# A change to a kernel

A Trainium2 kernel in raw Bass. Each change is traced through the code before it is run; then its result is given, and at the end why.

## The inputs

From the reference program:

~~~python
D_MODEL = 1024
BATCH = 1
SEQ = 1024
DEPTH = 2
DEC_BATCH = 1
DEC_SEQ = 32
PAST_LEN = 2048
CHUNK = 64
HEAD_DIM = 64
A_HEADS = 6
A_KV_HEADS = 2
A_GROUP = A_HEADS // A_KV_HEADS
WINDOW = 128
A_PAST_CHUNKS = WINDOW // CHUNK
B_HEADS = 5
B_PAST_CHUNKS = 8
B_REACH = B_PAST_CHUNKS * CHUNK
B_MAX_REL = 256
B_REL_SIZE = B_MAX_REL + CHUNK
C_HEADS = 5
C_QBLOCK = 128
FORGET_BIAS = 3.0
T5_BUCKETS = 32
T5_MAX_DIST = 128
D_FF = 4 * D_MODEL
ALPHA = (2 * DEPTH) ** 0.25
BETA = (8 * DEPTH) ** -0.25
LN_EPS = 1e-5
RMS_EPS = 1e-6
A_Q_W = A_HEADS * HEAD_DIM
A_KV_W = A_KV_HEADS * HEAD_DIM
B_W = B_HEADS * HEAD_DIM
C_W = C_HEADS * HEAD_DIM
IN_SIZES = (A_Q_W, A_KV_W, A_KV_W, B_W, B_W, B_W, C_W, C_W, C_W, C_HEADS)
IN_W = sum(IN_SIZES)
IN_SPLITS = tuple(sum(IN_SIZES[: i + 1]) for i in range(len(IN_SIZES) - 1))
kernel_name = "hybrid_streaming_encoder_step"
_drawn_inputs = setup_inputs
def setup_inputs(seed: int = 0) -> dict:
    key = jax.random.key(seed)
    ks = jax.random.split(key, 32)
    f32 = jnp.float32
    def nrm(k, shape, s=1.0):
        return s * jax.random.normal(k, shape, f32)
    la = min(WINDOW, PAST_LEN)
    lb = min(B_REACH, PAST_LEN)
    return {
        "x_prompt": nrm(ks[0], (BATCH, SEQ, D_MODEL)),
        "x_sample": nrm(ks[1], (DEC_BATCH, DEC_SEQ, D_MODEL)),
        "cache_a_k": nrm(ks[2], (DEPTH, DEC_BATCH, la, A_KV_HEADS, HEAD_DIM)),
        "cache_a_v": nrm(ks[3], (DEPTH, DEC_BATCH, la, A_KV_HEADS, HEAD_DIM)),
        "cache_b_k": nrm(ks[4], (DEPTH, DEC_BATCH, lb, B_HEADS, HEAD_DIM)),
        "cache_b_v": nrm(ks[5], (DEPTH, DEC_BATCH, lb, B_HEADS, HEAD_DIM)),
        "cache_c_k": nrm(ks[6], (DEPTH, DEC_BATCH, PAST_LEN, C_HEADS, HEAD_DIM)),
        "cache_c_v": nrm(ks[7], (DEPTH, DEC_BATCH, PAST_LEN, C_HEADS, HEAD_DIM)),
        "cache_c_lf": jax.nn.log_sigmoid(nrm(ks[8], (DEPTH, DEC_BATCH, PAST_LEN, C_HEADS)) + FORGET_BIAS),
        "c_prompt": nrm(ks[9], (BATCH, D_MODEL)),
        "c_sample": nrm(ks[10], (DEC_BATCH, D_MODEL)),
        "w_ada": nrm(ks[11], (DEPTH, D_MODEL, 6 * D_MODEL), D_MODEL ** -0.5),
        "b_ada": nrm(ks[12], (DEPTH, 6 * D_MODEL), 0.02),
        "w_in": nrm(ks[13], (DEPTH, D_MODEL, IN_W), D_MODEL ** -0.5),
        "a_sink": nrm(ks[14], (DEPTH, A_HEADS), 0.5),
        "t5_table": nrm(ks[15], (T5_BUCKETS, A_HEADS), 0.5),
        "b_rel": nrm(ks[16], (DEPTH, B_HEADS, B_REL_SIZE), 0.5),
        "b_f": FORGET_BIAS + nrm(ks[17], (DEPTH, C_HEADS), 0.5),
        "g_out": 1.0 + nrm(ks[18], (DEPTH, D_MODEL), 0.05),
        "w_out": nrm(ks[19], (DEPTH, D_MODEL, D_MODEL), BETA * D_MODEL ** -0.5),
        "ln1_g": 1.0 + nrm(ks[20], (DEPTH, D_MODEL), 0.05),
        "ln1_b": nrm(ks[21], (DEPTH, D_MODEL), 0.02),
        "w1": nrm(ks[22], (DEPTH, D_MODEL, D_FF), D_MODEL ** -0.5),
        "w2": nrm(ks[23], (DEPTH, D_FF, D_MODEL), BETA * D_FF ** -0.5),
        "ln2_g": 1.0 + nrm(ks[24], (DEPTH, D_MODEL), 0.05),
        "ln2_b": nrm(ks[25], (DEPTH, D_MODEL), 0.02),
    }
def setup_inputs(seed=0):
    import zlib
    import numpy as np
    out = dict(_drawn_inputs(seed))
    spreads = {}
    factors = {'cache_c_lf': 4.447, 'a_sink': 8.0, 'g_out': 3.925}
    for name, (base, spread) in spreads.items():
        noise = np.random.default_rng([zlib.crc32(name.encode()), seed]).standard_normal(out[name].shape)
        drawn = base * np.exp(spread * noise) if base else spread * noise
        out[name] = jnp.asarray(drawn.astype(out[name].dtype))
    for name, factor in factors.items():
        out[name] = (out[name] * factor).astype(out[name].dtype)
    return out
~~~

## The kernel

This version passes the check below. Parts that the changes do not touch are left out, as marked.

~~~python
import math
from contextlib import ExitStack
import numpy as np
import concourse.bass as bass
from concourse import mybir
F32 = mybir.dt.float32
F32R = mybir.dt.float32r
ALU = mybir.AluOpType
ACT = mybir.ActivationFunctionType
AX_X = mybir.AxisListType.X
P = 128
D = 1024
KT = D // P
DEPTH = 2
SEQ, DEC = 1024, 32
PAST = 2048
T = SEQ + DEC
NPT = SEQ // P
NTT = NPT + 1
NB = 352
HD = 64
AH, AKV, BH, CH = 6, 2, 5, 5
# ... lines 23 to 25 left out
QSCALE = HD ** -0.5
MASKED = -1.0e30
# ... lines 28 to 35 stand in the diff
R_STEPS, G_STEPS = 3, 11
CW = 2048
# ... lines 38 to 41 left out
VW = KT * VC
FROWS, CROWS = NTT * 5, PAST // P * 5
EXT_A, EXT_B = 2 * P + 127, 5 * P + 127
def rows_of(t):
    return P if t < NPT else DEC
def build(nc, io):
# ... lines 48 to 55 left out
    scr_a = nc.dram_tensor("scr_bias_a", [AH, P * EXT_A], F32, kind="Internal").ap()
    scr_b = nc.dram_tensor("scr_bias_b", [DEPTH * BH, P * EXT_B], F32, kind="Internal").ap()
# ... lines 58 to 65 left out
    def at(name, off, shape, dt=F32):
        assert sbase + off + size(shape) <= limit, (name, sbase + off + size(shape), limit)
        return nc.alloc_sbuf_tensor_at(name, shape, dt, offset=sbase + off)
    with ExitStack() as ctx:
        def sem(name):
            return ctx.enter_context(nc.semaphore(name))
# ... lines 72 to 76 left out
        ident = keep("ident", [P, P])
# ... lines 78 to 84 left out
        mods = keep("mods", [P, 48, 2])
# ... lines 86 to 100 left out
        W0 = pos[0]
        WB = 4 * VW
        raw = [at(f"w_raw{s}", W0 + s * WB, [P, VW]) for s in range(2)]
        w_hi = [at(f"w_hi{s}", W0 + (2 + s) * WB, [P, VW], F32R) for s in range(2)]
        w_lo = [at(f"w_lo{s}", W0 + (4 + s) * WB, [P, VW], F32R) for s in range(2)]
# ... lines 106 to 113 stand in the diff
        ada_b = [at(f"w_ada_b{s}", Q0 + 16640 + s * 4096, [P, D]) for s in range(2)]
        ada_prod = [at(f"ada_products{s}", Q0 + 24832 + s * 4096, [P, D]) for s in range(2)]
# ... lines 116 to 123 stand in the diff
        x_all = at("row_tiles", Q0 + 40960, [P, NTT, D])
        u_hi = at("u_hi", U0, [P, KT, T], F32R)
        u_lo = at("u_lo", U0 + 33792, [P, KT, T], F32R)
# ... lines 127 to 138 left out
        acc = at("acc_t", Q0 + 7168, [P, KT, T])
        ln_g = at("ln_gain", Q0 + 77824, [P, D])
# ... lines 141 to 150 stand in the diff
        exta = at("ext_a_row", W0 + 20480, [AH, EXT_A])
        onehot = at("t5_onehot", W0 + 24576, [32, EXT_A])
# ... lines 153 to 181 left out
        psum = ctx.enter_context(nc.psum_tensor("psum", [P, 8, 512], F32))
        lin = [psum[:, 0:3, 0:NB], psum[:, 3:6, 0:NB]]
        wide = [psum[:, 2 * i:2 * i + 2, :].rearrange("p a b -> p (a b)") for i in range(4)]
        tr2 = [w.rearrange("p (b c) -> p b c", c=P) for w in wide]
        all_sems = []
        def S(name):
            s = sem(name)
            all_sems.append(s)
            return s
        def load_tables(act):
            nc.scalar.preload_act_table_set("natural_log_exp_and_others")
        counts = {}
        class Own:
            def __init__(self, eng, own):
                self.eng, self.own, self.count, self.last = eng, own, counts, None
            def did(self, ins, s=None):
                s = self.own if s is None else s
                ins.then_inc(s, 1)
                self.count[id(s)] = self.count.get(id(s), 0) + 1
                self.last = (s, self.count[id(s)])
            def settle(self):
                self.eng.wait_ge(*self.last)
# ... lines 204 to 225 left out
        def sp_conditions(sp, stage, l, first=0, last=None):
# ... lines 227 to 249 left out
        raw_free, w_ready, w_used, pool_step = S("raw_free"), S("weights_split"), S("split_free"), S("pool_steps")
# ... lines 251 to 282 left out
        def pool_split(pool, n, s, hi=None, lo=None):
            c = width(n)
            hi, lo = w_hi[s] if hi is None else hi, w_lo[s] if lo is None else lo
            pool.wait_ge(raw_in[s], (n - s) * 8 + 16)
            if hi is w_hi[s]:
                pool.wait_ge(w_used, n + 1)
            pool.sem_inc(pool_turn, 1)
            pool.tensor_copy(hi[:, 0:c], raw[s][:, 0:c]).then_inc(pool_step, 1)
            pool.wait_ge(pool_step, 2 * n + 1)
            pool.tensor_tensor(lo[:, 0:c], raw[s][:, 0:c], hi[:, 0:c].bitcast(F32), ALU.subtract).then_inc(pool_step, 1)
            pool.wait_ge(pool_step, 2 * n + 2)
            pool.sem_inc(w_ready, 1)
            pool.sem_inc(raw_free, 1)
        def pool_weights(pool, first, count):
            if first < IN_CH:
                for n in range(first, first + count):
                    pool_split(pool, n, n % 2)
            else:
                pairs(pool, first, count, lambda n, s: pool_split(pool, n, s))
        def three_pass(pe, out, s, cols, a_hi, a_lo):
            n = len(cols)
            for b in range(3):
                for k, c in enumerate(cols):
                    for w, a in ((w_hi, a_hi), (w_lo, a_hi), (w_hi, a_lo)):
                        mm = pe.matmul(out[:, b, :], w[s][:, c:c + P], a[:, k, b * NB:(b + 1) * NB],
                                       start=(k == 0 and w is w_hi and a is a_hi),
                                       stop=(k == n - 1 and a is a_lo))
            return mm
        def tile_stats(own, x, t, done=None):
# ... lines 312 to 341 left out
        def turned_feed(pe, use, depth, turn_tiles=None):
# ... lines 343 to 358 left out
        def turned_project(pe, use, n, s, done):
            def depth(k):
                if k == 0:
                    pe.wait_ge(w_ready, n + 1)
                for m in range(2):
                    c = 256 * k + P * m
                    for b in range(3):
                        for w, a in ((w_hi, u_hi), (w_lo, u_hi), (w_hi, u_lo)):
                            mm = pe.matmul(lin[m][:, b, :], w[s][:, c:c + P], a[:, k, b * NB:(b + 1) * NB],
                                           start=(k == 0 and w is w_hi and a is u_hi), stop=(k == KT - 1 and a is u_lo))
                    if k == KT - 1:
                        mm.then_inc(done, 1)
            turned_feed(pe, use, depth)
        def read_turned_rows(act, use, scale, shift, between=None):
            base = (KT + 1) * use
            for k in range(KT):
                act.wait_ge(t_turned, base + k + 2)
                if k >= 1:
                    act.wait_ge(t_lo, base + k)
                if shift is None:
                    act.activation(turned[k % 2][:], wide[3], ACT.Copy, scale=scale[:, k:k + 1]).then_inc(t_read, 1)
                else:
                    act.activation(turned[k % 2][:], wide[3], ACT.Identity, bias=mods[:, shift + k, 0:1],
                                   scale=mods[:, scale + k, 0:1]).then_inc(t_read, 1)
                if between is not None:
                    between(k)
        def split_turned_rows(own, use, scale, shift):
# ... lines 386 to 403 left out
            for k in range(KT):
# ... lines 405 to 408 left out
                dve.tensor_tensor(lo, turned[k % 2][:], hi.bitcast(F32), ALU.subtract).then_inc(t_lo, 1)
        def turn(pe, dst, src, r, done):
            for k in range(KT):
                mm = pe.transpose(dst[:, k, 0:r], src[0:r, k * P:(k + 1) * P], ident[0:r, 0:r])
            mm.then_inc(done, 1)
        t_turned, t_read, t_lo = S("rows_turned"), S("turned_rows_read"), S("turned_rows_low")
        r_var, r_log, r_root, dve_step = S("rows_var"), S("rows_log"), S("rows_root"), S("dve_steps")
# ... lines 416 to 426 left out
        d_bias, d_ost = ([S(f"d_{n}{s}") for s in range(2)] for n in ("bias_loaded", "o_stored"))
        d_kb, d_qb, d_pool, d_mask, d_sc, d_lg, d_nm, d_ex, d_es = (
            S("d_keys_built"), S("d_queries_built"), S("d_pool"), S("d_masked"), S("d_scores"), S("d_logits"),
            S("d_negmax"), S("d_probs"), S("d_sink"))
        d_tr, d_hi, d_lo, d_pv, d_den, d_out = (
            S("d_turned"), S("d_probs_high"), S("d_probs_low"), S("d_attended"), S("d_inverse"), S("d_head_out"))
        d_first_hi, d_first = S("d_first_keys_high"), S("d_first_keys_low")
        d_norm, d_rounded = S("d_head_normed"), S("d_constants_rounded")
# ... lines 435 to 448 left out
                                                         S("f_x1"), S("f_second_sums"), S("f_x1_normed"))
# ... lines 450 to 457 stand in the diff
        for h in range(BH):
            heads.append(("b", h, 3 + h // 2, h % 2, 1 + h // 2, 128 + HD * h, 384 + HD * h))
# ... lines 460 to 465 left out
        def norm_rows(eng, tiles, done):
            for t in tiles:
                r = rows_of(t)
                x = x_all[0:r, t, :]
                eng.tensor_scalar(x, x, rsb[0:r, 4, t:t + 1], rsb[0:r, 3, t:t + 1], ALU.mult, ALU.add).then_inc(done, 1)
        def norm_rows_act(act, tiles, done):
            for t in tiles:
                r = rows_of(t)
                x = x_all[0:r, t, :]
                act.activation(x, x, ACT.Identity, bias=rsb[0:r, 3, t:t + 1], scale=rsb[0:r, 4, t:t + 1]).then_inc(done, 1)
        def sp_chunks(sp, l, first=0, last=None):
            for n in range(ADA_PE[l])[first:last]:
                if l == 0:
                    sp.dma_start(ada_w[n][:], io["w_ada_k"][l, n]).then_inc(ada_ch[n], 16)
                else:
                    if n >= 3:
                        sp.wait_ge(ada_mm, sum(ADA_PE[:l]) + n - 2)
                    sp.dma_start(ada_r[n % 3][:], io["w_ada_k"][l, n]).then_inc(ada_ch[n % 3], 16)
        def pe_chunks(pe, l, first, last):
            for n in range(first, last):
# ... lines 486 to 491 left out
                for m in (2 * n, 2 * n + 1):
                    for k in range(KT):
                        c0 = 256 * k + P * (m % 2)
# ... lines 495 to 759 left out
        for l in range(DEPTH):
# ... lines 761 to 1421 left out
            with nc.Block() as block:
# ... lines 1423 to 1572 left out
                def _(dve):
# ... lines 1574 to 1631 left out
                    dve.sem_inc(e_two, 1)
# ... lines 1633 to 1635 left out
                    for k in range(NI + 2):
# ... lines 1637 to 1639 left out
                            head_out(k - 2)
                        if k >= 3:
# ... lines 1642 to 1647 stand in the diff
            def figure_columns(g, n):
                return rsb[:, 4, 0:3 * NPT].rearrange("p (t g) -> p t g", g=3)[:, :, g:g + 1].broadcast_to([P, NPT, n])
            with nc.Block() as block:
                @block.sync
                def _(sp):
# ... lines 1653 to 1656 left out
                    for t in range(NTT):
                        r = rows_of(t)
                        sp.dma_start(x_all[0:r, t, :], x_rows(l, t)).then_inc(row_x[t], 16)
# ... lines 1660 to 1670 stand in the diff
                        x = x_all[:, 0:NPT, c0:c0 + HD]
                        pool.tensor_tensor(x, x, figure_columns(g, HD), ALU.mult).then_inc(f_rms, 1)
                    pool.wait_ge(t_lo, (KT + 1) + 2)
                    for j in (2, 3):
# ... lines 1675 to 1682 stand in the diff
                        for k in range(KT):
                            mm = pe.matmul(out[0:r, k * P:(k + 1) * P], mods[:, 16 + k, c:c + 1].broadcast_to([P, r]), ident[:],
# ... lines 1685 to 1708 left out
                    def first_three(k):
                        if k == 0:
                            pe.wait_ge(f_gate, 1)
                        if k % 2 == 0:
                            pe.wait_ge(w_ready, IN_CH + k // 2 + 1)
# ... lines 1714 to 1720 left out
                    for t in range(3, NTT):
                        pe.wait_ge(f_ev, NTT * USE + t - 2)
# ... lines 1723 to 1727 left out
                def _(act):
                    load_tables(act)
                    act.wait_ge(f_gp, 1)
                    act.activation(gate_p[:], wide[0], ACT.Copy).then_inc(f_gate, 1)
# ... lines 1732 to 1734 left out
                    for g, (c0, w) in enumerate(GROUPS):
                        x = x_all[0:DEC, NPT, c0:c0 + w]
# ... lines 1737 to 1743 stand in the diff
                def _(dve):
                    own = Own(dve, dve_step)
# ... lines 1746 to 1757 left out
                    for g in range(2):
                        own.did(dve.tensor_tensor(scaled_ident[g][:], ident_rows, figure_columns(g, P), ALU.mult), f_rms_bc)
# ... lines 1760 to 1865 stand in the diff
            assert numbers == list(range(numbers[0], numbers[-1] + 1))
            nc.gpsimd.sem_clear(range(numbers[0], numbers[-1] + 1))
# ... lines 1868 to 1899 left out
def t5_onehot():
    rel = np.arange(EXT_A) - 255
    half, exact = 16, 8
# ... lines 1903 to 1911 left out
def chunked(w, width):
    d, k, n = w.shape
    return w.reshape(d, k // P, P, n // width, width).transpose(0, 3, 2, 1, 4).reshape(d, n // width, P, -1)
def kernel(x_prompt, x_sample, cache_a_k, cache_a_v, cache_b_k, cache_b_v, cache_c_k, cache_c_v, cache_c_lf,
# ... lines 1916 to 1920 left out
    aq, ak, av, bq, bk, bv, cq, ck, cv, cf = np.split(w_in, np.cumsum([384, 128, 128] + [320] * 6), axis=2)
    aq = aq.reshape(DEPTH, D, 2, 3, HD).transpose(0, 1, 3, 2, 4).reshape(DEPTH, D, 384)
# ... lines 1923 to 1942 stand in the diff
        "c_t": c.reshape(2, KT, P).transpose(2, 1, 0),
# ... lines 1944 to 1954 left out
    io, ins = {}, {}
    for name, a in arrays.items():
        a = np.ascontiguousarray(a)
        ins[f"in_{name}"] = a
        io[name] = nc.dram_tensor(f"in_{name}", a.shape, mybir.dt.from_np(a.dtype), kind="ExternalInput").ap()
    for name, shape in _OUT_SHAPES.items():
        io[name] = nc.dram_tensor(f"out_{name}", shape, F32, kind="ExternalOutput").ap()
# ... lines 1962 to 1968 left out
~~~

## The check

Each version is built for the chip and then run in the instruction-level simulator with its race detector on. The run must end, and the outputs must be finite and agree with the reference within bounds. A version can fail by a data race, a semaphore race, a deadlock, NaN or inf, wrong values, a read of memory that it has not written, or a refusal by the build. The simulator fills memory that was never written with NaN and refuses most reads of bytes that still belong to an earlier tile.

## Change 1, to the kernel above

~~~diff
--- before.py
+++ after.py
@@ -28,8 +28,23 @@
 IN_CH, OUT_CH = 10, 4
 K_CH, V_CH = 3, 3
 FF = 4096
-MLP_BLK = FF // 256
-CHUNKS = IN_CH - V_CH + OUT_CH + 2 * MLP_BLK
+CHUNKS = IN_CH - V_CH + OUT_CH
+SB = 4
+HT = KT // 2
+TH = 528
+NH2 = TH // 2
+UP_ORDER = ("M7", "M1", "M2", "M4", "M6", "M5", "M3")
+DOWN_ORDER = ("M2", "M4", "M5", "M3", "M7", "M1", "M6")
+PER = len(UP_ORDER)
+STEPS = [(s, half, name) for s in range(SB) for half, names in (("up", UP_ORDER), ("down", DOWN_ORDER)) for name in names]
+NSTEP = len(STEPS)
+CHAIN_HEAD = ("M7", "M2", "M5", "M6")
+WEIGHT_OF = {"M1": ((0, 0), (1, 1), 1), "M2": ((1, 0), (1, 1), 1), "M3": ((0, 0), None, 0), "M4": ((1, 1), None, 0),
+             "M5": ((0, 0), (0, 1), 1), "M6": ((1, 0), (0, 0), -1), "M7": ((0, 1), (1, 1), -1)}
+TOKEN_OF = {"M1": ((0, 0), (1, 1), 1), "M2": ((0, 0), None, 0), "M3": ((0, 1), (1, 1), -1), "M4": ((1, 0), (0, 0), -1),
+            "M5": ((1, 1), None, 0), "M6": ((0, 0), (0, 1), 1), "M7": ((1, 0), (1, 1), 1)}
+QUADS = ((1, 1), (0, 1), (0, 0), (1, 0))
+FEED = (4, 5, 6, 7, 0, 1, 2, 3)
 ADA_PE = (5, 8)
 ADA_SLOTS = 6
 ADA_B = 22
@@ -106,8 +121,8 @@
         U0 = W0 + 6 * WB
         Q0 = U0 + 67584
         ada_w = [at(f"w_ada{s}", U0 + s * 8192, [P, CW]) for s in range(max(ADA_PE))]
-        mlp_x = at("mlp_rows", U0, [P, NTT, D])
-        ada_r = [at(f"w_ada_r{s}", U0 + 36864 + 8192 * s, [P, CW]) for s in range(3)]
+        mlp_x = at("mlp_rows", W0 + 87040, [P, NTT, D])
+        ada_r = [at(f"w_ada_r{s}", W0 + 53248 + 8192 * s, [P, CW]) for s in range(3)]
         ada_a = [at(f"w_ada_a{s}", U0 + ADA_PE[0] * 8192 + s * 4096, [P, D]) for s in range(ADA_SLOTS)]
         c_rows = at("c_rows", Q0 + 8448, [P, 2, D])
         ada_junk = at("ada_products", Q0 + 16640, [P, D])
@@ -116,8 +131,8 @@
         ada_v = [at("w_ada_v", Q0, [P, D])]
         ada_junk_v = at("ada_products_v", Q0 + 4096, [P, D])
         row_junk_i = at("row_products_i", Q0 + 86016, [P, D])
-        row_junk = at("row_products", W0 + WB, [P, D])
-        gate_s = at("gate_sample", W0 + WB + 4096, [DEC, D])
+        row_junk = at("row_products", Q0, [P, D])
+        gate_s = at("gate_sample", Q0 + 4096, [DEC, D])
         gate_p = at("gate_prompt", Q0 + 86016, [P, D])
         wo_hi = w_hi + [at(f"w_out_hi{s}", Q0 + 8192 + 16384 * s, [P, CW], F32R) for s in range(2)]
         wo_lo = w_lo + [at(f"w_out_lo{s}", Q0 + 16384 + 16384 * s, [P, CW], F32R) for s in range(2)]
@@ -141,10 +156,17 @@
         ln_b = at("ln_bias", Q0 + 81920, [P, D])
         scaled_ident = [at(f"scaled_ident{g}", o, [P, NPT, P])
                         for g, o in enumerate((U0 + 63360, Q0 + 77824, Q0 + 81920))]
-        H0 = Q0 + 42240
-        h_hi = [at(f"h_hi{s}", H0 + s * 16896, [P, 2, T], F32R) for s in range(2)]
-        h_lo = [at(f"h_lo{s}", H0 + s * 16896 + 8448, [P, 2, T], F32R) for s in range(2)]
-        h_r = [at(f"h_relu{m}", H0 + 33792 + 4224 * m, [P, T]) for m in range(2)]
+        m_raw = {q: at(f"w_quarter{i}", W0 + 8192 * i, [P, 2, D]) for i, q in enumerate(QUADS)}
+        m_whi = [at(f"w_part_hi{s}", W0 + 32768 + 4096 * s, [P, D], F32R) for s in range(3)]
+        lo_at = (W0 + 45056, W0 + 49152, Q0 + 83200)
+        m_wlo = [at(f"w_part_lo{s}", o, [P, D], F32R) for s, o in enumerate(lo_at)]
+        m_wsum = [at(f"w_part_sum{s}", o, [P, D]) for s, o in enumerate(lo_at)]
+        m_thi = [at(f"token_part_hi{s}", W0 + 53248 + 16896 * s, [P, HT, TH], F32R) for s in range(2)]
+        m_tlo = [at(f"token_part_lo{s}", W0 + 61696 + 16896 * s, [P, HT, TH], F32R) for s in range(2)]
+        m_tsum = [at(f"token_part_sum{s}", W0 + 61696 + 16896 * s, [P, HT, TH]) for s in range(2)]
+        m_u = at("mlp_in", W0 + 87040, [P, KT, T])
+        m_h = at("mlp_hidden", Q0 + 40960, [P, KT, T])
+        m_rest = at("mlp_rest", Q0 + 74752, [P, HT, TH])
         v_hl = [at(f"v_parts{s}", U0 + 4096 * s, [P, NPT, 2, HD], F32R) for s in range(2)]
         A0 = U0 + 55296
         extb = [at(f"ext_b_row{i}", W0 + 4096 * i, [BH, EXT_B]) for i in range(DEPTH)]
@@ -450,8 +472,18 @@
         f_fig2, f_last = S("f_second_figures"), S("f_sample_x1")
         f_st = [S(f"rows_stored{i}") for i in range(4)]
         act_step, pool_row = S("act_steps"), S("pool_rows")
-        h_mm, h_ev = S("h_tile_done"), [S("h_tile_read0"), S("h_tile_read1")]
-        h_sqd, h_hid, h_rdy = S("h_squared"), S("h_high"), S("h_ready")
+        prompt_sems = [*d_bias, *d_ost, d_kb, d_qb, d_pool, d_mask, d_sc, d_lg, d_nm, d_ex, d_es, d_tr, d_hi, d_lo,
+                       d_pv, d_den, d_out, d_first_hi, d_first, d_norm, d_rounded]
+        (m_quarter11, m_quarter01, m_quarter00, m_quarter10, n_turned, n_rows, n_feed, n_wsum, n_whi, n_wlo, n_tsum,
+         n_thi, n_tlo_p, n_tlo_v, n_mm, n_evv, n_eva, n_sq, n_hid, n_fin, n_scaled) = prompt_sems[0:21]
+        q_in = {(1, 1): m_quarter11, (0, 1): m_quarter01, (0, 0): m_quarter00, (1, 0): m_quarter10}
+        m_sems = prompt_sems[0:21]
+        def prompt_semaphores_cleared(pool):
+            numbers = sorted(s.num for s in m_sems)
+            assert numbers == list(range(numbers[0], numbers[-1] + 1))
+            pool.sem_clear(range(numbers[0], numbers[-1] + 1))
+            for s in m_sems:
+                counts.pop(id(s), None)
         heads = []
         for h in range(AH):
             heads.append(("a", h, h % 3, h // 3, 0, HD * (h // 3), HD * h))
@@ -1642,6 +1674,9 @@
                             squares_bc(own, k - 3)
             UP0 = IN_CH + OUT_CH
             USE = min(l, 1)
+            def load_quarter(sp, l, n, q):
+                sp.dma_start(m_raw[q][:].rearrange("p j c -> p (j c)"), io["w_mlp"][(l * 2 * SB + n) * 4 + 2 * q[0] + q[1]])\
+                    .then_inc(q_in[q], 16)
             def bank_pair(t):
                 return wide[t % 3]
             ident_rows = ident[:].rearrange("p (t c) -> p t c", t=1).broadcast_to([P, NPT, P])
@@ -1660,11 +1695,15 @@
                         if t == 2:
                             sp.dma_start(ln_g[:], io["ln1_g"][bass.ds(l, 1), :].broadcast_to([P, D])).then_inc(f_ln, 16)
                             sp.dma_start(ln_b[:], io["ln1_b"][bass.ds(l, 1), :].broadcast_to([P, D])).then_inc(f_ln, 16)
-                    sp_weights(sp, l, UP0, 1)
+                    sp.wait_ge(raw_free, UP0 + 1)
+                    load_quarter(sp, l, 0, (1, 1))
+                    sp.wait_ge(raw_free, UP0 + 2)
+                    load_quarter(sp, l, 0, (0, 1))
                     chain_stores(sp, USE, lambda t: scr_x1[t * P:t * P + rows_of(t), :], 0, NTT)
                 @block.gpsimd
                 def _(pool):
                     own = Own(pool, pool_row)
+                    prompt_semaphores_cleared(pool)
                     pool.wait_ge(f_figures, 1)
                     pool.tensor_tensor(scaled_ident[2][:], ident_rows, figure_columns(2, P), ALU.mult).then_inc(f_rms, 1)
                     for g, c0 in ((1, 640), (2, 704)):
@@ -1675,8 +1714,6 @@
                         pool_split(pool, IN_CH + j, (IN_CH + j) % 2, wo_hi[j], wo_lo[j])
                     pool.wait_ge(f_ln, 32 * (USE + 1))
                     chain_pool(own, USE, 0, NPT)
-                    pool.wait_ge(f_last, USE + 1)
-                    pool_weights(pool, UP0, 1)
                 @block.tensor
                 def _(pe):
                     def gate_rows(c, r, out):
@@ -1737,7 +1774,7 @@
                         act.activation(x, o_smp[:, c0:c0 + w], ACT.Copy, scale=rsb[0:DEC, 4, 3 * NPT + g:3 * NPT + g + 1]).then_inc(f_rms_act, 1)
                     read_turned_rows(act, 1, g_out, None)
                     act.wait_ge(f_gp, 2)
-                    act.wait_ge(raw_free, UP0 + 2)
+                    act.wait_ge(t_lo, 2 * (KT + 1))
                     act.activation(gate_s[:], wide[3][0:DEC, :], ACT.Copy).then_inc(f_gate, 1)
                     chain_act(act, USE, row_junk, False)
                 @block.vector
@@ -1760,106 +1797,333 @@
                     own.settle()
                     split_turned_rows(own, 1, g_out, None)
                     chain_dve(own, USE, x_all, (l, 1), lambda t: gate_p[:] if t < NPT else gate_s[:],
-                              lambda: dve.sem_inc(w_used, OUT_CH), False)
-            LASTN = UP0 + 2 * MLP_BLK - 1
-            def mlp(eng, up, down):
-                up(0, UP0 % 2, UP0, 0, 0, True)
-                def step(i, par):
-                    up(i, (UP0 + 1) % 2, 2 * i + (UP0 - 1), 10 * i - 8, par, False)
-                    down(i - 1, UP0 % 2, 2 * i + UP0, 10 * i - 6, 1 - par, False)
-                step(1, 1)
-                with eng.Fori(0, (MLP_BLK - 2) // 2) as j:
-                    for r in range(2):
-                        step(2 * j + (r + 2), r)
-                down(MLP_BLK - 1, LASTN % 2, LASTN, 10 * MLP_BLK - 8, (MLP_BLK - 1) % 2, True)
+                              lambda: None, False)
+            def parity(g):
+                return g % 2
+            def half_slot(q):
+                return q % 3
+            def quarter_of(x, q):
+                return x[:, HT * q[0]:HT * q[0] + HT, TH * q[1]:TH * q[1] + TH]
+            def piece_of(x, q, m):
+                return x[:, HT * q[0] + m, TH * q[1]:TH * q[1] + TH]
+            def banks(m):
+                return psum[:, 2 * m:2 * m + 2, 0:NH2]
+            def split_two(a):
+                return a.rearrange("p (b c) -> p b c", c=NH2)
+            def source(g):
+                return m_u if STEPS[g][1] == "up" else m_h
+            def matrix_of(g):
+                return g // PER
+            SUMS_W = [sum(1 for s, half, name in STEPS[:g] if WEIGHT_OF[name][1]) for g in range(NSTEP + 1)]
+            SUMS_T = [sum(1 for s, half, name in STEPS[:g] if TOKEN_OF[name][1]) for g in range(NSTEP + 1)]
+            ACT_EV = [sum(1 for s, half, name in STEPS[:g] if half == "up" and name in ("M7", "M1", "M4", "M3"))
+                      for g in range(NSTEP + 1)]
+            DVE_EV = [sum(1 for s, half, name in STEPS[:g] if (half, name) != ("up", "M7")) for g in range(NSTEP + 1)]
+            def index_of(s, half, name):
+                return STEPS.index((s, half, name))
+            def quarters_ready(eng, g):
+                for q in WEIGHT_OF[STEPS[g][2]][0:2]:
+                    if q:
+                        eng.wait_ge(q_in[q], 16 * (matrix_of(g) + 1))
             with nc.Block() as block:
                 @block.sync
                 def _(sp):
-                    sp_weights(sp, l, UP0 + 1, 1)
-                    sp_weights(sp, l, UP0 + 2, 2 * MLP_BLK - 2)
+                    load_quarter(sp, l, 0, (0, 0))
+                    load_quarter(sp, l, 0, (1, 0))
+                    for n in range(1, 2 * SB):
+                        names = UP_ORDER if n % 2 == 1 else DOWN_ORDER
+                        done = {q: max(i for i, name in enumerate(names) if q in WEIGHT_OF[name][0:2]) for q in QUADS}
+                        for q in (((1, 1), (1, 0), (0, 1), (0, 0)) if n % 2 == 1 else ((0, 1), (1, 1), (0, 0), (1, 0))):
+                            sp.wait_ge(n_wlo, 2 * (PER * (n - 1) + done[q]) + 2)
+                            load_quarter(sp, l, n, q)
                     chain_stored(sp, USE + 1)
-                    sp.wait_ge(h_mm, 10 * MLP_BLK - 8)
+                    g = index_of(SB - 1, "up", UP_ORDER[-1])
+                    sp.wait_ge(n_tlo_p, g + 1 + HT // 2 - 1)
+                    sp.wait_ge(n_tlo_v, g)
                     mlp_rows_loaded(sp, 0, NTT)
                     if l + 1 < DEPTH:
+                        sp.wait_ge(n_mm, HT * NSTEP)
                         sp_chunks(sp, l + 1, 0, 3)
                 @block.gpsimd
                 def _(pool):
-                    def low(i, m, par):
-                        pool.wait_ge(h_hid, 2 * i + (m + 1))
-                        pool.tensor_tensor(h_lo[par][:, m, :], h_r[m][:], h_hi[par][:, m, :].bitcast(F32),
-                                           ALU.subtract).then_inc(h_rdy, 1)
-                    def up(i, s, n, g, par, first):
-                        if not first:
-                            pool_split(pool, n + 1, 1 - s)
-                        low(i, 0, par)
-                        if first:
-                            low(i, 1, par)
-                    def down(i, s, n, g, par, last):
-                        if not last:
-                            pool_split(pool, n + 1, 1 - s)
-                            low(i + 1, 1, 1 - par)
-                    pool.wait_ge(t_lo, 2 * (KT + 1) + 6)
-                    pool_weights(pool, UP0 + 1, 1)
-                    mlp(pool, up, down)
+                    def weight_low(q):
+                        g, j = q // 2, q % 2
+                        a, b, sign = WEIGHT_OF[STEPS[g][2]]
+                        s = half_slot(q)
+                        x = m_wsum[s][:] if b else m_raw[a][:, j, :]
+                        pool.wait_ge(n_whi, q + 1)
+                        pool.tensor_tensor(m_wlo[s][:], x, m_whi[s][:].bitcast(F32), ALU.subtract).then_inc(n_wlo, 1)
+                    def token_low(g):
+                        a, b, sign = TOKEN_OF[STEPS[g][2]]
+                        s = parity(g)
+                        x = m_tsum[s] if b else quarter_of(source(g), a)
+                        pool.wait_ge(n_thi, g)
+                        pool.tensor_tensor(m_tlo[s][:, 0:2, :], x[:, 0:2, :], m_thi[s][:, 0:2, :].bitcast(F32), ALU.subtract)\
+                            .then_inc(n_tlo_p, 1)
+                    weight_low(0)
+                    for i in range(HT):
+                        pool.wait_ge(n_hid, i + 1)
+                        pool.tensor_tensor(m_tlo[0][:, i, :], m_tsum[0][:, i, :], m_thi[0][:, i, :].bitcast(F32), ALU.subtract)\
+                            .then_inc(n_tlo_p, 1)
+                        if i == 0:
+                            weight_low(1)
+                    for g in range(1, NSTEP):
+                        if g == 1:
+                            weight_low(2)
+                            token_low(1)
+                        else:
+                            token_low(g)
+                            weight_low(2 * g)
+                        weight_low(2 * g + 1)
                 @block.tensor
                 def _(pe):
-                    def up(i, s, n, g, par, first):
-                        if first:
-                            turned_project(pe, 2, n, s, h_mm)
-                            return
-                        pe.wait_ge(w_ready, n + 1)
-                        for m in range(2):
-                            pe.wait_ge(h_ev[m], 5 * i - 3)
-                            three_pass(pe, lin[m], s, [256 * k + P * m for k in range(KT)], u_hi, u_lo).then_inc(h_mm, 1)
-                    def down(i, s, n, g, par, last):
-                        pe.wait_ge(w_ready, n + 1)
-                        pe.wait_ge(h_rdy, 2 * i + 2)
-                        for m in range(KT):
-                            pe.wait_ge(h_ev[m % 2], 5 * i + (2 + m // 2 + (not last)))
-                            three_pass(pe, lin[m % 2], s, [D * k + P * m for k in range(2)], h_hi[par], h_lo[par])\
-                                .then_inc(h_mm, 1)
-                    mlp(pe, up, down)
+                    for k in range(KT):
+                        mm = pe.transpose(psum[:, 2, k * DEC:(k + 1) * DEC], x_all[0:DEC, NPT, k * P:(k + 1) * P],
+                                          ident[0:DEC, 0:DEC])
+                    mm.then_inc(n_turned, 1)
+                    def turn_depth(i):
+                        if i >= 2:
+                            pe.wait_ge(n_feed, i - 1)
+                        k = FEED[i]
+                        for t in range(NPT):
+                            mm = pe.transpose(wide[3 - i % 2][:, t * P:(t + 1) * P], x_all[:, t, k * P:(k + 1) * P], ident[:])
+                        mm.then_inc(n_turned, 1)
+                    def product(g, m):
+                        name = STEPS[g][2]
+                        first = name in CHAIN_HEAD
+                        if m == 0:
+                            pe.wait_ge(n_tlo_p, g + HT)
+                            if g > 0:
+                                pe.wait_ge(n_tlo_v, g)
+                        if m % 2 == 0:
+                            pe.wait_ge(n_wlo, 2 * g + m // 2 + 1)
+                        if g > 0:
+                            if ACT_EV[g] > ACT_EV[g - 1]:
+                                pe.wait_ge(n_eva, HT * ACT_EV[g - 1] + m + 1)
+                            if DVE_EV[g] > DVE_EV[g - 1]:
+                                pe.wait_ge(n_evv, HT * DVE_EV[g - 1] + m + 1)
+                        s, w = parity(g), half_slot(2 * g + m // 2)
+                        for b in range(2):
+                            for k in range(HT):
+                                c = 256 * k + P * (m % 2)
+                                for a, t in ((m_whi, m_thi), (m_wlo, m_thi), (m_whi, m_tlo)):
+                                    mm = pe.matmul(banks(m)[:, b, :], a[w][:, c:c + P], t[s][:, k, NH2 * b:NH2 * b + NH2],
+                                                   start=(first and k == 0 and a is m_whi and t is m_thi),
+                                                   stop=(k == HT - 1 and t is m_tlo), skip_group_check=not first)
+                        mm.then_inc(n_mm, 1)
+                    for i in range(6):
+                        turn_depth(i)
+                    product(0, 0)
+                    turn_depth(6)
+                    pe.wait_ge(n_rows, 1)
+                    product(0, 1)
+                    turn_depth(7)
+                    pe.wait_ge(n_feed, 8)
+                    product(0, 2)
+                    product(0, 3)
+                    for g in range(1, NSTEP):
+                        for m in range(HT):
+                            product(g, m)
                 @block.scalar
                 def _(act):
                     load_tables(act)
-                    act.sem_inc(h_ev[0], 1)
-                    act.sem_inc(h_ev[1], 1)
-                    read_turned_rows(act, 2, 32, 24)
-                    def up(i, s, n, g, par, first):
-                        for m in range(2):
-                            if not first:
-                                act.wait_ge(h_rdy, 2 * i + (m - 1))
-                            act.wait_ge(h_mm, g + (m + 1))
-                            if m == 1:
-                                act.sem_inc(w_used, 1)
-                            act.activation(h_r[m][:].rearrange("p (b c) -> p b c", c=NB), lin[m], ACT.Relu).then_inc(h_ev[m], 1)
-                            act.wait_ge(h_sqd, 2 * i + (m + 1))
-                            act.activation(h_hi[par][:, m, :], h_r[m][:], ACT.Copy).then_inc(h_hid, 1)
-                    mlp(act, up, lambda *a: None)
+                    own = Own(act, act_step)
+                    def weight_high(q):
+                        g, j = q // 2, q % 2
+                        a, b, sign = WEIGHT_OF[STEPS[g][2]]
+                        s = half_slot(q)
+                        if b:
+                            act.wait_ge(n_wsum, 2 * SUMS_W[g] + j + 1)
+                            x = m_wsum[s][:]
+                        else:
+                            quarters_ready(act, g)
+                            x = m_raw[a][:, j, :]
+                        if q >= 3:
+                            act.wait_ge(n_mm, HT * ((q - 3) // 2) + 2 * ((q - 3) % 2) + 2)
+                        act.activation(m_whi[s][:], x, ACT.Copy).then_inc(n_whi, 1)
+                    def token_high(g):
+                        s, half, name = STEPS[g]
+                        a, b, sign = TOKEN_OF[name]
+                        if b:
+                            act.wait_ge(n_tsum, SUMS_T[g])
+                            x = m_tsum[parity(g)][:]
+                        else:
+                            if g >= 2:
+                                act.wait_ge(n_mm, HT * (g - 1))
+                            if half == "down":
+                                act.wait_ge(n_hid, HT + 2 * HT * s + (HT if name == "M2" else 2 * HT))
+                            x = quarter_of(source(g), a)
+                        act.activation(m_thi[parity(g)][:], x, ACT.Copy).then_inc(n_thi, 1)
+                    def evict(g, m):
+                        s, half, name = STEPS[g]
+                        if half != "up" or name not in ("M7", "M1", "M4", "M3"):
+                            return
+                        q = {"M7": (1, 1), "M1": (0, 0), "M4": (1, 0), "M3": (0, 1)}[name]
+                        out = piece_of(m_h, q, m)
+                        act.wait_ge(n_mm, HT * g + m + 1)
+                        func = ACT.Copy if name in ("M7", "M1") else ACT.Relu
+                        own.did(act.activation(split_two(out), banks(m), func), n_eva)
+                        if func is ACT.Relu:
+                            own.settle()
+                            own.did(act.activation(out, out, ACT.Square), n_sq)
+                    def gate(m):
+                        act.wait_ge(n_fin, m + 1)
+                        for q in ((1, 0), (0, 0), (0, 1), (1, 1)):
+                            scale = 40 + HT * q[0] + m
+                            x = piece_of(acc, q, m)
+                            n = TH if q[1] == 0 else TH - DEC
+                            ins = act.activation(x[:, 0:n], x[:, 0:n], ACT.Copy, scale=mods[:, scale, 0:1])
+                            if q[1] == 1:
+                                ins = act.activation(x[:, n:TH], x[:, n:TH], ACT.Copy, scale=mods[:, scale, 1:2])
+                        ins.then_inc(n_scaled, 1)
+                    weight_high(0)
+                    weight_high(1)
+                    for i, k in enumerate(FEED):
+                        act.wait_ge(n_turned, i + 2)
+                        act.activation(m_u[:, k, 0:SEQ], wide[3 - i % 2], ACT.Identity, bias=mods[:, 24 + k, 0:1],
+                                       scale=mods[:, 32 + k, 0:1]).then_inc(n_feed, 1)
+                        if i == 5:
+                            weight_high(2)
+                    for g in range(1, NSTEP):
+                        if g >= 2:
+                            evict(g - 2, 3)
+                        token_high(g)
+                        if g >= 2:
+                            weight_high(2 * g)
+                        evict(g - 1, 0)
+                        evict(g - 1, 1)
+                        weight_high(2 * g + 1)
+                        evict(g - 1, 2)
+                    for m in range(HT):
+                        gate(m)
                 @block.vector
                 def _(dve):
-                    def square(i, m, first):
-                        dve.wait_ge(h_ev[m], 2 if first else 5 * i - 2)
-                        dve.tensor_tensor(h_r[m][:], h_r[m][:], h_r[m][:], ALU.mult).then_inc(h_sqd, 1)
-                    def up(i, s, n, g, par, first):
-                        square(i, 0, first)
-                        square(i, 1, first)
-                    def down(i, s, n, g, par, last):
-                        for m in range(KT):
-                            dve.wait_ge(h_mm, g + (m + 1))
-                            if m == KT - 1:
-                                dve.sem_inc(w_used, 1)
-                            for b0, b1, c0, c1, c in ((0, 2, 0, NB, 0), (2, 3, 0, SEQ - 2 * NB, 0), (2, 3, SEQ - 2 * NB, NB, 1)):
-                                a = acc[:, m, b0 * NB + c0:(b1 - 1) * NB + c1].rearrange("p (b c) -> p b c", b=b1 - b0)
-                                y = lin[m % 2][:, b0:b1, c0:c1]
-                                if isinstance(i, int) and i == 0:
-                                    ins = dve.tensor_scalar(a, y, mods[:, 40 + m, c:c + 1], None, ALU.mult)
-                                else:
-                                    ins = dve.scalar_tensor_tensor(a, y, mods[:, 40 + m, c:c + 1], a, ALU.mult, ALU.add)
-                            ins.then_inc(h_ev[m % 2], 1)
-                    split_turned_rows(Own(dve, dve_step), 2, 32, 24)
-                    dve.wait_ge(t_lo, 3 * (KT + 1))
-                    mlp(dve, up, down)
+                    own = Own(dve, dve_step)
+                    def weight_sum(q):
+                        g, j = q // 2, q % 2
+                        a, b, sign = WEIGHT_OF[STEPS[g][2]]
+                        if not b:
+                            return
+                        quarters_ready(dve, g)
+                        if q >= 3:
+                            dve.wait_ge(n_mm, HT * ((q - 3) // 2) + 2 * ((q - 3) % 2) + 2)
+                        own.did(dve.tensor_tensor(m_wsum[half_slot(q)][:], m_raw[a][:, j, :], m_raw[b][:, j, :],
+                                                  ALU.add if sign > 0 else ALU.subtract), n_wsum)
+                    def token_sum(g):
+                        s, half, name = STEPS[g]
+                        a, b, sign = TOKEN_OF[name]
+                        if not b:
+                            return
+                        if g >= 2:
+                            dve.wait_ge(n_mm, HT * (g - 1))
+                        if half == "down":
+                            own.settle()
+                            dve.wait_ge(n_sq, 2 * HT * s + (HT if name == "M4" else 2 * HT))
+                        x = source(g)
+                        own.did(dve.tensor_tensor(m_tsum[parity(g)][:], quarter_of(x, a), quarter_of(x, b),
+                                                  ALU.add if sign > 0 else ALU.subtract), n_tsum)
+                    def token_low(g):
+                        a, b, sign = TOKEN_OF[STEPS[g][2]]
+                        s = parity(g)
+                        x = m_tsum[s] if b else quarter_of(source(g), a)
+                        dve.wait_ge(n_thi, g)
+                        own.did(dve.tensor_tensor(m_tlo[s][:, 2:4, :], x[:, 2:4, :], m_thi[s][:, 2:4, :].bitcast(F32),
+                                                  ALU.subtract), n_tlo_v)
+                    def accumulate(dst, m, op, first, done):
+                        if first:
+                            ins = dve.tensor_copy(split_two(dst), banks(m))
+                        else:
+                            own.settle()
+                            ins = dve.tensor_tensor(split_two(dst), split_two(dst), banks(m), op)
+                        own.did(ins, done)
+                    def relu_square(x, done):
+                        own.settle()
+                        own.did(dve.scalar_tensor_tensor(x, x, 0.0, x, ALU.max, ALU.mult), done)
+                    def evict_up(g, m, s, name):
+                        h11, h22 = piece_of(m_h, (0, 0), m), piece_of(m_h, (1, 1), m)
+                        if name == "M7":
+                            return
+                        dve.wait_ge(n_mm, HT * g + m + 1)
+                        if name in ("M1", "M4", "M3"):
+                            dve.wait_ge(n_eva, HT * ACT_EV[g] + m + 1)
+                        if name == "M1":
+                            own.did(dve.tensor_tensor(split_two(h22), banks(m), split_two(h22), ALU.subtract), n_evv)
+                        elif name == "M2":
+                            accumulate(h11, m, ALU.subtract, False, None)
+                            accumulate(h22, m, ALU.subtract, False, n_evv)
+                        elif name == "M4":
+                            accumulate(h11, m, ALU.add, False, n_evv)
+                        elif name == "M6":
+                            accumulate(h22, m, ALU.add, False, n_evv)
+                        elif name == "M5":
+                            accumulate(h11, m, ALU.subtract, False, None)
+                            accumulate(h22, m, ALU.subtract, False, n_evv)
+                            relu_square(h11, n_hid)
+                        elif name == "M3":
+                            accumulate(h22, m, ALU.add, False, n_evv)
+                            relu_square(h22, n_hid)
+                    def finish(m):
+                        y11, y12, y21, y22 = (piece_of(acc, q, m) for q in ((0, 0), (0, 1), (1, 0), (1, 1)))
+                        own.settle()
+                        own.did(dve.tensor_tensor(y11, y11, y22, ALU.subtract))
+                        own.settle()
+                        own.did(dve.tensor_tensor(y22, y11, y12, ALU.add))
+                        own.did(dve.tensor_tensor(y11, y11, y21, ALU.add))
+                        own.settle()
+                        own.did(dve.tensor_tensor(y22, y22, m_rest[:, m, :], ALU.subtract), n_fin)
+                    def evict_down(g, m, s, name):
+                        y = {"M2": (1, 1), "M5": (1, 1), "M4": (1, 0), "M3": (0, 1), "M1": (0, 0)}
+                        dve.wait_ge(n_mm, HT * g + m + 1)
+                        if name == "M7":
+                            accumulate(m_rest[:, m, :], m, ALU.add, s == 0, n_evv)
+                        elif name == "M6" and s == SB - 1:
+                            dve.wait_ge(n_scaled, m + 1)
+                            gates = mods[:, 40 + HT + m, :]
+                            y22 = piece_of(acc, (1, 1), m)
+                            for b, c0, c1, c in ((0, 0, NH2, 0), (1, 0, NH2 - DEC, 0), (1, NH2 - DEC, NH2, 1)):
+                                x = y22[:, NH2 * b + c0:NH2 * b + c1]
+                                own.did(dve.scalar_tensor_tensor(x, banks(m)[:, b, c0:c1], gates[:, c:c + 1], x,
+                                                                 ALU.mult, ALU.add))
+                        elif name == "M6":
+                            accumulate(m_rest[:, m, :], m, ALU.subtract, False, n_evv)
+                        else:
+                            accumulate(piece_of(acc, y[name], m), m, ALU.add, s == 0 and name != "M5", n_evv)
+                            if name == "M1" and s == SB - 1:
+                                finish(m)
+                    def evict(g, m):
+                        s, half, name = STEPS[g]
+                        (evict_up if half == "up" else evict_down)(g, m, s, name)
+                    weight_sum(0)
+                    weight_sum(1)
+                    rows = m_u[:, :, SEQ:T]
+                    wide_of = lambda a: a.rearrange("p (k c) -> p k c", c=1).broadcast_to([P, KT, DEC])
+                    dve.wait_ge(n_turned, 1)
+                    own.did(dve.tensor_tensor(rows, psum[:, 2, 0:KT * DEC].rearrange("p (k c) -> p k c", c=DEC),
+                                              wide_of(mods[:, 32:32 + KT, 1]), ALU.mult), n_rows)
+                    own.settle()
+                    own.did(dve.tensor_tensor(rows, rows, wide_of(mods[:, 24:24 + KT, 1]), ALU.add))
+                    own.settle()
+                    for i in range(HT):
+                        dve.wait_ge(n_feed, i + 1)
+                        own.did(dve.tensor_tensor(m_tsum[0][:, i, :], m_u[:, HT + i, 0:TH], m_u[:, HT + i, TH:T], ALU.add))
+                        own.settle()
+                        own.did(dve.tensor_copy(m_thi[0][:, i, :], m_tsum[0][:, i, :]), n_hid)
+                    weight_sum(2)
+                    dve.wait_ge(n_feed, KT)
+                    for g in range(1, NSTEP):
+                        if g >= 2:
+                            evict(g - 2, 3)
+                        token_sum(g)
+                        if g >= 2:
+                            weight_sum(2 * g)
+                        evict(g - 1, 0)
+                        token_low(g)
+                        evict(g - 1, 1)
+                        weight_sum(2 * g + 1)
+                        evict(g - 1, 2)
+                    evict(NSTEP - 2, 3)
+                    for m in range(HT):
+                        evict(NSTEP - 1, m)
             nc.all_engine_barrier()
             counts.clear()
             numbers = sorted(s.num for s in all_sems)
@@ -1923,20 +2187,16 @@
     pad = np.zeros((DEPTH, D, VF - KVW - CH), w_in.dtype)
     w_v = chunked(np.concatenate([av, bv, cv, cf, pad], axis=2), VC).reshape(DEPTH * V_CH, P, VW)
     w_in = np.concatenate([ak, bk, ck, aq, bq, cq], axis=2)
-    up = chunked(np.asarray(w1), 256)
-    down = np.asarray(w2).reshape(DEPTH, MLP_BLK, 2, P, D).transpose(0, 1, 3, 2, 4).reshape(DEPTH, MLP_BLK, P, CW)
-    order = [up[:, 0:1]]
-    for i in range(1, MLP_BLK):
-        order += [up[:, i:i + 1], down[:, i - 1:i]]
-    order.append(down[:, MLP_BLK - 1:])
+    w1q = np.asarray(w1).reshape(DEPTH, 2, HT, P, SB, 2, 2, 256).transpose(0, 4, 5, 1, 3, 6, 2, 7)
+    w2q = np.asarray(w2).reshape(DEPTH, SB, 2, HT, P, 2, 2, 256).transpose(0, 1, 5, 2, 4, 6, 3, 7)
+    w_mlp = np.stack([w1q, w2q], axis=2).reshape(DEPTH * SB * 2 * 4, P, CW)
     w_ada = np.asarray(w_ada)
     w_all = np.concatenate([chunked(w_in, 256),
                             np.asarray(w_out).reshape(DEPTH, OUT_CH, 2, P, D).transpose(0, 1, 3, 2, 4)
-                            .reshape(DEPTH, OUT_CH, P, CW)]
-                           + order, axis=1).reshape(DEPTH * CHUNKS, P, CW)
+                            .reshape(DEPTH, OUT_CH, P, CW)], axis=1).reshape(DEPTH * CHUNKS, P, CW)
     c = np.concatenate([np.asarray(c_prompt), np.asarray(c_sample)], axis=0)
     arrays = {
-        "x_prompt": x_prompt, "x_sample": x_sample, "w_all": w_all, "w_v": w_v,
+        "x_prompt": x_prompt, "x_sample": x_sample, "w_all": w_all, "w_v": w_v, "w_mlp": w_mlp,
         "f_sel": tiles_of_head(NPT, NTT, 1), "r_sel": tiles_of_head(PAST // P, PAST // P, -1),
         "w_ada_k": chunked(w_ada[:, :, 0:256 * max(ADA_PE)], 256),
         "w_ada_t": w_ada.transpose(0, 2, 1).reshape(DEPTH, 48, P, D),
~~~

### Trace

1. The diff in order.
   - Constants: `CHUNKS` shrinks to 11; seven-product tables appear, `NSTEP` = 4·2·7 = 56.
   - `mlp_x` and `ada_r` move to W0 offsets; `row_junk` and `gate_s` move to Q0 and Q0+4096.
   - `h_*` go; `m_raw`, `m_whi`, `m_wlo`/`m_wsum`, `m_thi`, `m_tlo`/`m_tsum`, `m_u`, `m_h`, `m_rest` come.
   - 21 prompt semaphores are renamed and cleared on Pool.
   - Front block: quarters (1,1) and (0,1) are prefetched, and the waits around `gate_s` change.
   - The MLP block is rewritten on all engines, with four PSUM bank pairs.
   - Host: `w_mlp` is added and the MLP chunks leave `w_all`.

2. Host layout. `w1q` becomes (layer, s, output half, K half, P, j, HT, 256), and `w2q` has the same order. Stacking on axis 2 gives index `(l*2*SB+n)*4+2*q[0]+q[1]`, as `load_quarter` uses. One row is 2·4·256 = 2048 = `CW`. Column `256*k+P*(m%2)` with j = m//2 addresses output 128·m. `w_all` holds 1792/256 + 4 = 11 chunks, equal to `CHUNKS`.

3. Algebra of up. The tables are Strassen's products. Banks hold M7, M7+M1, M2, M2+M4, M6, M5, M5+M3. h22 = M7, then bank − h22 = M1, then −M2 +M6 −M5 +(M5+M3) = M1−M2+M6+M3. h11 = M7+M1 −M2 +(M2+M4) −M5. The quarters (1,0) and (0,1) are M2+M4 and M5+M3. All four are right.

4. Algebra of down. acc22 = M2+M5, acc21 = M2+M4, acc12 = M5+M3, acc11 = M7+M1, rest = M7−M6. `finish` forms y11−y22 = M7+M1−M2−M5. Then y22 = that + acc12 − rest = M1−M2+M3+M6, and y11 = that + acc21. The last M6 is absent from rest and is added with its gate afterwards, so it counts once.

5. Does the semaphore clear race with the new DMAs? The list gives 4+9+3+3+2 = 21 before `d_norm`, in creation order, so the numbers are contiguous. SP waits `raw_free` 15 and 16. Chunk n's load waits n+1 in a two-slot scheme, so 15 means split 12 is done and 16 means split 13 is done. Both splits follow the clear on Pool, so the increments are ordered behind it. The earlier blocks' uses are in left-out lines and are taken as ended at the block boundary. `counts.pop` matches the hardware clear.

6. Prefetch memory. (1,1) covers W0..8192, inside raw[0]. (0,1) covers W0+8192..16384, the end of raw[0] and raw[1]; wait 16 covers both. `row_junk` and `gate_s` have left that range. Their new place is guarded by `t_lo` ≥ 18 = 2·(KT+1), both uses complete. Other tenants of Q0 are in left-out lines.

7. Addresses. V needs 773 columns over three chunks, so VC ≥ 258 and WB ≥ 8256. `mlp_x` ends at W0+123904, and `acc` starts at W0+6·WB+74752 ≥ W0+124288: disjoint. Token slots are 2·16896 from W0+53248, ending at 87040 where `m_u` starts. `m_h` ends at Q0+74752, `m_rest` at 83200, and `m_wlo[2]` at 87296, below the existing `row_junk_i` end of 90112. `m_h` overlaps `x_all`: ACT's first `evict` comes after its feed loop, whose last wait is `n_turned` 9, so every transpose has ended. Later users of moved `mlp_x` are not printed.

8. First trips on PE. The sample transposes use bank 2; depths alternate pairs 3 and 2. Depth i waits `n_feed` i−1, so the reader of i−2 is done. `product(0,0)` uses pair 0 after `n_tlo_p` 4. `product(0,1)` takes banks 2 and 3 after `n_rows`. Pairs 2 and 3 wait `n_feed` 8. ACT's `weight_high(2)` after i = 5 needs `n_wsum` 3, which DVE gives after four feeds. DVE needs nothing from feed 6, so no cycle forms.

9. Steady trip g=2. ACT: `evict(0,3)` at `n_mm` 4, `token_high(2)` at `n_mm` 4, `weight_high(4)` at `n_wsum` 5. DVE: `weight_sum(4)` at `n_mm` 4, then `evict(1,0)` at `n_mm` 5 and `n_eva` 5. PE's `product(1,0)` needs `n_eva` 1, `n_tlo_p` 5, `n_tlo_v` 1 and `n_wlo` 3, all produced earlier. ACT and DVE both read a bank at M1; DVE waits for ACT's `n_eva`, and PE waits for both before rewriting. The Trainium skill's PSUM page makes two engines on one bank and quadrant a collision; these waits exclude it.

10. Accumulation bits. Only heads pass `start`, once in each of the two banks. M1, M4 and M3 add with flag 0 over columns 0:264 set by their heads, in the same bank, as the PSUM page describes. The group check is skipped on those continuations.

11. Up to down, g=7. `token_high(7)` needs `n_hid` 8: 4 initial and 4 from M5. DVE's `evict(5,3)` supplies the last at the start of its own g=7. M4 needs `n_sq` 4, M5 `n_hid` 12, M3 `n_sq` 8; each comes from an eviction placed earlier. Overwriting `m_h` at g=14 follows `product(14,0)`, which follows every token read of step 13.

12. Quarter reloads. After up, last uses are (1,1):3, (1,0):4, (0,1):5, (0,0):6, which is SP's order. After down, (0,1):4, (1,1):5, then 6 and 6. Each waits `n_wlo` past both halves, and Pool's low follows the ACT and DVE reads. The following matrix needs them first in that order.

13. Can the row reload hit live `m_u`? SP waits `n_tlo_p` 48+2 = 50, while Pool has 4+47 = 51 only after step 47, M5, which reads `m_u` directly. The printed count is short by itself. SP also waits `n_tlo_v` 48. DVE reaches `token_low(48)` after `evict(47,0)`, which waits `n_mm` 189; `product(47,0)` waited `n_tlo_p` 51. Step 48's Pool low reads `m_tsum`. The read is therefore ordered. `ada_r` waits `n_mm` 224, the total.

14. Last trip. `finish(m)` raises `n_fin`; ACT gates all four quarters and raises `n_scaled`; DVE then adds M6 at `gates` row 44+m, sample columns last 32. Lengths 264+232+32 = 528. DVE reads one PSUM tensor per instruction, and Pool touches SBUF only.

15. No fault was met in the printed lines. The riskiest access is the `mlp_rows_loaded` overwrite of `m_u`, closed by `pe.wait_ge(n_tlo_p, g + HT)` through `evict(47,0)`. The remaining doubt lies in unprinted tenants of Q0 and of the new `mlp_x` range. The forecast is a pass.

Verdict before the run: it passes the check (chance of passing: 76 in 100).

### Result

The version passed the check. It also gave the right result on a Trainium2 chip.

## Why change 1 passed

A near version failed with a data race:

~~~text
PsumBankConflict: PSUM bank conflict (core 0): DVE READ(psum) and the earlier Activation READ(psum) both use PSUM bank 0, partitions 0-31, and nothing orders them: the earlier instruction is Activation instruction #557 and engine DVE is only synchronized with Activation instructions through #550.
Prior Instruction I-16429 : ACT Activation wait:S[d_probs_high]>=5 out=[dt.float32@mlp_hidden_156_set:[[8448, 128], [1, 528]]] in=[dt.float32@psum_set:[[4096, 128], [512, 2], [1, 264]], 0, 1, 0] func=ActivationFunctionType.Copy  update:S[d_attended]++1
[cut]
~~~

From that version to this one:

~~~diff
--- before.py
+++ after.py
@@ -2045,9 +2045,9 @@
                             return
                         dve.wait_ge(n_mm, HT * g + m + 1)
+                        if name in ("M1", "M4", "M3"):
+                            dve.wait_ge(n_eva, HT * ACT_EV[g] + m + 1)
                         if name == "M1":
-                            dve.wait_ge(n_eva, HT * ACT_EV[g - 1] + m + 1)
                             own.did(dve.tensor_tensor(split_two(h22), banks(m), split_two(h22), ALU.subtract), n_evv)
                         elif name == "M2":
-                            dve.wait_ge(n_eva, HT * ACT_EV[g - 1] + m + 1)
                             accumulate(h11, m, ALU.subtract, False, None)
                             accumulate(h22, m, ALU.subtract, False, n_evv)
~~~

The easiest place to break is a bank pair that two engines read after one product. In up steps M1, M4 and M3, ACT reads `banks(m)` into `m_h` (Copy at M1, Relu at M4 and M3) while DVE combines the same banks. `dve.wait_ge(n_mm, HT * g + m + 1)` orders DVE behind PE's product, not behind ACT's read of the same step. The line that keeps it right is `dve.wait_ge(n_eva, HT * ACT_EV[g] + m + 1)` for those three names. At g=1, m=0 it asks for 4·1+0+1 = 5, which is ACT's own M1 copy.

The near version asked at M1 for `ACT_EV[g - 1]`: 4·0+0+1 = 1, only M7's copy. In its message `d_probs_high` is `n_mm` (index 14 of the reused list) and `d_attended` is `n_eva` (16). The ACT read waits `n_mm` 5 and is a Copy, so it is M1's copy at g=1, m=0. The DVE read is the M1 subtract into `h22`: the next DVE read of bank 0, M2's at m=0, waits in the near version for `n_eva` 4·1+0+1 = 5, which is this copy. M4 and M3 had no such wait either (not run separately).

M2 may lose its wait: M1's eviction already covers the `h11` copy. The rule, two engines on one bank and quadrant, reads included, comes from the message and the Trainium skill's PSUM page, which makes it a hardware error.

The trace in hindsight. Step 9 decided it: it saw that ACT and DVE both read a bank at M1 and found the wait, `n_mm` 5 and `n_eva` 5. It did not name M4 and M3, which the same line covers with 4·2+m+1 and 4·3+m+1. Step 15 chose the `m_u` reload as the riskiest access; the near version's failure lay at step 9's place instead. Steps 5, 6 and 7 rested on left-out lines: earlier uses of the reused semaphores, the `raw_free` scheme, and tenants of Q0 and `mlp_x`. The simulator pass settles those doubts for the simulator; the chip's right result is separate evidence.

To carry over. When an eviction is shared by two engines that read the same PSUM bank, check that the second reader waits for the first engine's eviction of the same step, by recounting the prefix index (`ACT_EV[g]` against `ACT_EV[g - 1]`) at the first trip.
